# A change to a kernel

A Trainium2 kernel in Tile. Each change is traced through the code before it is run; then its result is given, and at the end why.

## The inputs

From the reference program:

~~~python
D_MODEL = 1024
BATCH = 1
SEQ = 512
DEPTH = 1
ATTN_HEADS = D_MODEL // 256
ATTN_HEAD_DIM = 64
ATTN_V_DIM = 2 * ATTN_HEAD_DIM
ATTN_QK_WIDTH = ATTN_HEADS * 2 * ATTN_HEAD_DIM
ATTN_V_WIDTH = ATTN_HEADS * ATTN_V_DIM
Q_BLOCK = 128
NEG_INF = -1e30
REL_BUCKETS = 32
REL_MAX_DISTANCE = 128
SSM_GROUP_CH = 16
SSM_WIDTH = D_MODEL // 2
SSM_GROUPS = SSM_WIDTH // SSM_GROUP_CH
SSM_STATE = 64
SSM_DT_MIN = 1e-3
SSM_DT_MAX = 1e-1
SSM_EIG_MAX_RE = -1e-4
N_BRANCHES = 2
SPLIT_Q = ATTN_QK_WIDTH
SPLIT_K = SPLIT_Q + ATTN_QK_WIDTH
SPLIT_V = SPLIT_K + ATTN_V_WIDTH
SPLIT_U = SPLIT_V + SSM_WIDTH
IN_WIDTH = SPLIT_U + N_BRANCHES * D_MODEL
MOE_GROUPS = 4
MOE_EXPERTS_PER_GROUP = 8
MOE_EXPERTS = MOE_GROUPS * MOE_EXPERTS_PER_GROUP
MOE_TOP_K = 2
MOE_D_FF = D_MODEL // 2
MOE_BLOCK = 256
NORM_EPS = 1e-6
SUBLN_EPS = 1e-5
kernel_name = 'hybrid_diffattn_s5_hiermoe_block'
~~~

The reference program's inputs, by name, type and shape:

~~~text
x: float32 [1, 512, 1024]
c: float32 [1, 1024]
w_ada: float32 [1, 1024, 6144]
b_ada: float32 [1, 6144]
norm1_g: float32 [1, 1024]
w_in: float32 [1, 1024, 4096]
rel_bias: float32 [32, 4]
lambda_q1: float32 [1, 64]
lambda_k1: float32 [1, 64]
lambda_q2: float32 [1, 64]
lambda_k2: float32 [1, 64]
subln_g: float32 [1, 128]
ssm_lambda_re: float32 [1, 32, 64]
ssm_lambda_im: float32 [1, 32, 64]
ssm_log_step: float32 [1, 32]
ssm_b_re: float32 [1, 32, 64, 16]
ssm_b_im: float32 [1, 32, 64, 16]
ssm_c_re: float32 [1, 32, 16, 64]
ssm_c_im: float32 [1, 32, 16, 64]
ssm_d: float32 [1, 32, 16]
w_glu: float32 [1, 512, 1024]
w_proj_attn: float32 [1, 512, 1024]
w_proj_ssm: float32 [1, 512, 1024]
w_out: float32 [1, 1024, 1024]
norm2_g: float32 [1, 1024]
w_router_group: float32 [1, 1024, 4]
b_router_group: float32 [1, 4]
w_router_expert: float32 [1, 4, 1024, 8]
b_router_expert: float32 [1, 4, 8]
w_expert_in: float32 [1, 32, 1024, 1024]
w_expert_out: float32 [1, 32, 512, 1024]
final_g: float32 [1024]
~~~

## The kernel

This version passes the check below. Parts that the changes do not touch are left out, as marked.

~~~python
import math
from contextlib import ExitStack
from itertools import zip_longest
import concourse.bass as bass
import concourse.tile as tile
from concourse import mybir
from concourse._compat import with_exitstack
F32 = mybir.dt.float32
F32R = mybir.dt.float32r
BF16 = mybir.dt.bfloat16
I32 = mybir.dt.int32
AF = mybir.ActivationFunctionType
OP = mybir.AluOpType
AX = mybir.AxisListType
PSUM = bass.MemoryType.PSUM
DRAM = bass.MemoryType.DRAM
T, D = 512, 1024
KC = D // 128
NT = T // 128
NE = 32
CAP = 64
H = 4
NST = 16
# ... lines 24 to 27 left out
C3 = TWO_PI - C1 - C2
INV_2PI = 1.0 / TWO_PI
LAMBDA_INIT = 0.8 - 0.6 * math.exp(-0.3 * 0)
SUBLN_EPS = 1e-5
LN2_HI = 0.693359375
LN2_LO = math.log(2.0) - LN2_HI
NWS = 4
NWH = 4
RING = 17
NMA, NXT, NMB, NW = 1, 4, 6, 8
B1, B2 = [1.8] * 8, [1.2] * 8
# ... lines 39 to 46 stand in the diff
NCST = 824
def _ap(t, off, pat):
    a = t[:] if not isinstance(t, bass.AP) else t
    return bass.AP(tensor=a.tensor, offset=a.offset + off, ap=pat)
@with_exitstack
def hybrid_block(ctx: ExitStack, tc: tile.TileContext, x, cols, cst, ada_a, ada_b, b_rows, bc_rows, lamv, relb,
                 onehot, units, rw, rb, bpad, cpad, w_ein, w_eout, out):
    nc = tc.nc
    V, S, G, TE = nc.vector, nc.scalar, nc.gpsimd, nc.tensor
    per = ctx.enter_context(tc.tile_pool(name="per", bufs=1))
    psum = ctx.enter_context(tc.tile_pool(name="psum", bufs=1, space=PSUM))
    dram = ctx.enter_context(tc.tile_pool(name="dram", bufs=1, space=DRAM))
    def bank(i, shape=(128, 512), name=None):
        return psum.tile(list(shape), F32, tag=f"b{i}", name=name or f"bank{i}")
    p1 = ExitStack()
    late = p1.enter_context(tc.tile_pool(name="late", bufs=1))
    split = p1.enter_context(tc.tile_pool(name="split", bufs=1))
    early = p1.enter_context(tc.tile_pool(name="early", bufs=1))
    mid = p1.enter_context(tc.tile_pool(name="mid", bufs=1))
    def t1(tag, shape, dt=F32, name=None):
        pool = late if tag[:-1] == "tmp" else mid if tag[:-1] in ("BT", "CT", "sgA", "xs") else early
        return pool.tile(list(shape), dt, tag=tag, name=name or tag)
    kept = [None]
    def emit(o, f):
        if kept[0] is None:
            return f()
        kept[0].append((0.1 + math.prod(o.shape[1:]) / 960, f))
    def tt(o, a, b, op, eng=None):
        return emit(o, lambda: (eng or V).tensor_tensor(o, a, b, op=op))
    def ts(o, a, s1, op0, s2=None, op1=None, eng=None):
        return emit(o, lambda: (eng or V).tensor_scalar(o, a, s1, s2, op0=op0, **({"op1": op1} if op1 is not None else {})))
    def stt(o, a, s, b, op0, op1, **k):
        return emit(o, lambda: V.scalar_tensor_tensor(o, a, s, b, op0=op0, op1=op1, **k))
    def in_steps(stages):
        for fs in stages:
            ops = []
            for f in fs:
                kept[0] = []
                f()
                ops.append(kept[0])
# ... lines 87 to 91 left out
    def f32(a):
        return a.bitcast(F32)
    colt = per.tile([128, NCOL], F32, name="colt")
    nc.sync.dma_start(colt, cols)
    xs = [per.tile([128, D], F32, name=f"X{i}", tag=f"X{i}") for i in range(NT)]
    for i in range(NT):
        nc.sync.dma_start(xs[i], x[i * 128:(i + 1) * 128, :])
    cstt = per.tile([128, NCST], F32, name="cstt")
    ident = colt[:, COL["ident"]:COL["ident"] + 128]
    iota = cstt[:, 0:512]
    i64 = cstt[:, CST["i64"]:CST["i64"] + 64]
    def col(name, n=1, off=0):
        return colt[:, COL[name] + off:COL[name] + off + n]
    def const(name, v, dt=F32, shape=(128, 1)):
        t = per.tile(list(shape), dt, name=name)
        V.memset(t, v)
# ... lines 108 to 113 left out
    def load(u):
        if u not in wst:
            wst[u] = mid.tile([128, 1024], F32, tag="WS", bufs=NWS, name=f"ws{u}")
            nc.sync.dma_start(wst[u], units[u])
    def unit_parts(u):
        load(u)
        st = wst[u]
        if u >= 44:
            v = st.rearrange("p (k f) -> p k f", k=2)
            tt(v, v, gate1[0][:, None, 512 * (u >= 48):512 * (u >= 48) + 512].to_broadcast([128, 2, 512]), OP.mult, eng=G)
        hi = split.tile([128, 1024], F32R, tag="WH", bufs=NWH, name=f"wh{u}")
        lo = split.tile([128, 1024], F32R, tag="WL", bufs=NWH, name=f"wl{u}")
        wu[u] = [(hi[:, 512 * q:512 * q + 512], lo[:, 512 * q:512 * q + 512]) for q in range(2)]
        return (lambda: S.activation(hi, st, AF.Copy) if u else V.tensor_copy(hi, st)), lambda: tt(lo, st, f32(hi), OP.subtract)
# ... lines 128 to 141 left out
    def mm3(o, w, xx, start, stop, w_first=True):
        wh, wl = w
        xh, xl = xx
        prs = ((wh, xh), (wh, xl), (wl, xh))
        for i, (a, b) in enumerate(prs):
            if not w_first:
                a, b = b, a
            TE.matmul(o, a, b, start=start and i == 0, stop=stop and i == 2)
    def mm3x(o, st, mv, start, stop):
        (sh, sl), (mh, ml) = st, mv
        for i, (a, b) in enumerate(((sh, mh), (sh, ml), (sl, mh))):
            TE.matmul(o, a, b, start=start and i == 0, stop=stop and i == 2)
# ... lines 154 to 156 left out
    V.tensor_copy(c32, cact[:, :, None].to_broadcast([128, KC, 32]))
    def pair(shape=(128, 2, 512), name="pair"):
        return psum.tile(list(shape), F32, tag="b23", name=name)
    def two(i, name):
        if i == 0:
            return [bank(0, name=name), bank(1, name=name)]
# ... lines 163 to 165 left out
    names = ("lr", "st", "mag", "ang", "k", "r", "ar", "sn", "cs", "are", "aim", "fh", "fl", "f4h", "f4l", "den", "nr",
             "cor", "coi", "t0", "t1", "mag4", "c1i", "c2r", "c2i", "c3r", "c3i", "c4r", "c4i", "t2", "t3")
    P_ = {n: prm[:, i] for i, n in enumerate(names)}
    lre, lim, lst = col("lre", NST), col("lim", NST), col("ls", NST)
    ki = early.tile([128, NST], I32, name="ki")
    def exp_(o, v, k, r):
        ts(r, v, -87.0, OP.max, 88.0, OP.min)
        ts(k, r, 1.0 / math.log(2.0), OP.mult, MAGIC, OP.add)
        ts(k, k, -MAGIC, OP.add)
        stt(r, k, -LN2_HI, r, OP.mult, OP.add)
        stt(r, k, -LN2_LO, r, OP.mult, OP.add)
        ts(o, r, 1.0 / 5040, OP.mult)
        for f in (720, 120, 24, 6, 2, 1):
            stt(o, o, 1.0 / f, r, OP.add, OP.mult)
        ts(ki, k, 127.0, OP.add)
        ts(ki, ki, 23, OP.logical_shift_left)
# ... lines 182 to 187 left out
    def params_a():
        p = P_
        ts(p["lr"], lre, -1e-4, OP.min)
        return [[lambda: exp_(p["st"], lst, p["k"], p["t1"]), lambda: den_(p)], [lambda: mag_(p), lambda: range_(p)]]
    def range_(p):
        tt(p["ang"], lim, p["st"], OP.mult)
        src, k = p["ang"], p["sn"]
        for _ in range(2):
            ts(k, src, INV_2PI, OP.mult, MAGIC, OP.add)
            ts(k, k, -MAGIC, OP.add)
# ... lines 198 to 201 left out
        ts(p["r"], p["r"], 3.1415925, OP.min, -3.1415925, OP.max)
# ... lines 203 to 260 left out
    def scale_x(c0, c1, act=False):
# ... lines 262 to 266 left out
    BE = [[], []]
# ... lines 268 to 283 left out
    def setup_b(half):
        for tg in (("gate2", "xs1"), ("X2", "X3"))[half]:
            pool = mid if tg == "xs1" else per
            BE[half].append(pool.tile([128, NST // 2, 4, 32], F32, tag=tg, name="BE"))
# ... lines 288 to 290 left out
        c0 = t1("AD0", [128, 2, 512], name="c0")
# ... lines 292 to 313 left out
            g = per.tile([128, 4, 4, 32], F32, tag=("P0", "rt")[c], name="G") if half else t1(f"v{2 + c}", [128, 4, 4, 32], name="G")
# ... lines 315 to 322 left out
    def table(c):
        tmp = t1(f"tmp{c % 2}", [128, 2, 4, 128], name="tabtmp")
        ph, kk = tmp[:, 0], tmp[:, 1]
# ... lines 326 to 407 left out
        S.activation(hT(k)[0], xTp[k], AF.Identity, scale=g, bias=s_)
        S.activation(hfs[k], xTp[k], AF.Identity, scale=g, bias=s_)
# ... lines 410 to 474 left out
        S.activation(qT[h], ps, AF.Copy, scale=0.125)
# ... lines 476 to 480 left out
        return bank(flip[0], name=name)
    def in_chunk(b0):
        ps = abank()
# ... lines 484 to 488 left out
        ps = in_chunk(48 + 8 * m)
# ... lines 490 to 495 left out
        ps = [bank(b, name="vps") for b in (0, 1, 5, 6)]
# ... lines 497 to 511 left out
        ps = abank()
# ... lines 513 to 519 left out
    c0 = setup_c()
# ... lines 521 to 525 left out
    def ssm_rotate(c):
# ... lines 527 to 533 left out
        cs, sn = cosT[c], sinT[c]
# ... lines 535 to 549 left out
    def ssm_back(c, z):
# ... lines 551 to 554 left out
        cs, sn = cosT[c], sinT[c]
# ... lines 556 to 609 left out
    def ada_unit(i):
# ... lines 611 to 616 left out
        for j in range(4):
            TE.matmul(mvb[r][32 * j:32 * j + 32], c32[:, k], st[:, 256 * j:256 * j + 256], start=k == 0, stop=k == KC - 1,
                      skip_group_check=True)
# ... lines 620 to 632 left out
        ps = bank(5 + j, (4, 320), "tvp")
# ... lines 634 to 669 left out
        kd[h] = part_tile(("gate2", "X0")[h % 2], [128, 2, T], "kd")
        kl[h] = part_tile(("P0", "rt")[h % 2], [128, T], "kl")
# ... lines 672 to 681 left out
    def attn_scores(h, qb):
# ... lines 683 to 687 left out
        ps = two(1, "sc")
        for m in range(2):
            r = slice(64 * m, 64 * m + 64)
            cs = slice(128 * qb, 128 * qb + 128)
# ... lines 692 to 731 left out
        S.activation(yah[h], tpf, AF.Copy, scale=g08)
# ... lines 733 to 794 left out
    xs = [per.tile([128, D], F32, name=f"x1_{i}", tag=f"X{i}") for i in range(NT)]
# ... lines 796 to 811 left out
    for i in range(4):
        m2s = []
        for m in (2 * i, 2 * i + 1):
# ... lines 815 to 825 left out
            m2s.append(m2)
        for j in range(2):
            cs = slice(256 * i + 128 * j, 256 * i + 128 * j + 128)
            v = m2s[j].rearrange("p (i t) -> p i t", t=128)
            S.activation(mh[:, :, cs], v, AF.Copy, scale=0.5)
            stt(ml[:, :, cs], v, 0.5, f32(mh[:, :, cs]), OP.mult, OP.subtract)
    rwt = late.tile([128, KC, 36], F32, name="rwt")
    nc.sync.dma_start(rwt, rw)
    crow = late.tile([128, 36], F32, name="crow")
    nc.sync.dma_start(crow, _ap(rb, 0, [[0, 128], [1, 36]]))
    ubf = late.tile([128, 128], BF16, name="ubf")
    V.tensor_copy(ubf, cstt[:, CST["ustr"]:CST["ustr"] + 128])
    Msum = [per.tile([128, NE], BF16, name=f"Ms{i}") for i in range(NT)]
    Rm = per.tile([128, NT, NE], F32, name="Rm")
    Cw = per.tile([128, NT, NE], F32, name="Cw")
    cwt = per.tile([128, NT, NE // 2, 6], F32R, name="cwt")
# ... lines 842 to 858 left out
    h2h, h2l, xg_ = ([None] * NT for _ in range(3))
    def n_(i, j):
        return nx[:, i, j:j + 1]
    def inv_norm(i, s_):
        v, y, t = n_(i, 4), n_(i, 5), n_(i, 6)
        S.activation(t, s_, AF.Sqrt, bias=eps6, scale=1.0 / D)
        ts(v, s_, 1.0 / D, OP.mult, 1e-6, OP.add)
        V.reciprocal(y, t)
# ... lines 867 to 870 left out
    def rank_of(rk, v, n, g, tri):
        sh_ = [128, g, n, n]
        d, e = (late.tile(sh_, BF16, tag=f"{a}{n}", name=a) for a in ("gt", "eq"))
        tt(d, v[:, :, None, :].to_broadcast(sh_), v[:, :, :, None].to_broadcast(sh_), OP.subtract)
        tri = tri[:, None].to_broadcast(sh_)
# ... lines 876 to 880 left out
        stt(e2, d2, 0.0, t2, OP.is_equal, OP.mult)
        stt(d2, d2, 0.0, e2, OP.is_gt, OP.add)
        V.tensor_reduce(rk, d, axis=AX.X, op=OP.add)
    def x1_part(i, c0, n, ps):
        cs = slice(c0, c0 + n)
        tt(xs[i][:, cs], xs[i][:, cs], ps, OP.add)
        if c0 == 0 and i == NT - 1:
            xg_[i] = t1("tmp0", [128, D], name="xg")
            tt(xg_[i][:, cs], xs[i][:, cs], g2s[:, cs], OP.mult, eng=G)
        elif c0:
            if i < NT - 1:
                xg_[i] = per.tile([128, D], F32, tag="gate2", name="xg")
                tt(xg_[i][:, :T], xs[i][:, :T], g2s[:, :T], OP.mult, eng=G)
            tt(xg_[i][:, cs], xs[i][:, cs], g2s[:, cs], OP.mult)
        S.activation(ps, xs[i][:, cs], AF.Square, accum_out=n_(i, 1 if c0 else 0))
        if c0:
            tt(n_(i, 0), n_(i, 0), n_(i, 1), OP.add)
        if c0 + n == D:
            inv_norm(i, n_(i, 0))
    def mtile(k, i):
        ks = slice(128 * k, 128 * k + 128)
        return mh[:, i, ks], ml[:, i, ks]
    turned, nturn, last = {}, [0], []
    def turn(src_, key):
        nturn[0] ^= 1
        tp = bank(7, (128, 4, 128), "h2tp") if nturn[0] else pair((128, 8, 128), "h2tp")
        n = src_.shape[1] // 128
        for k in range(n):
            TE.transpose(tp[:, k], src_[:, 128 * k:128 * k + 128], ident)
        turned[key] = late.tile([128, 4, 128], F32, tag="hf", bufs=2, name="h2T")
        S.copy(turned[key][:, :n], tp[:, :n])
    def logits(lp, key, c0, n, start=True, stop=True):
        for k in range(n // 128):
            TE.matmul(lp, turned[key][:, k], rwt[:, c0 // 128 + k], start=start and k == 0, stop=stop and k == n // 128 - 1,
                      skip_group_check=True)
    P0 = per.tile([128, NT, 2, CAP], F32R, tag="P0", name="P0")
    lp4 = bank(6, (128, NT + 1, 72), "lp4")
    lps = [lp4[:, i, :36] for i in range(NT + 1)]
    def stage_t(i, c0=0, n=T):
        turn(xg_[i][:, c0:c0 + n], (i, c0))
    def stage_l(i, c0=None, n=T):
        L = La[:, i]
        if c0 is None:
            for q in range(2):
                logits(lps[i], (i, T * q), T * q, T, q == 0, q == 1)
            stt(L, lps[i], n_(i, 7), crow, OP.mult, OP.add)
        else:
            logits(lps[i], (i, c0), c0, n)
            if c0 == 0:
                V.tensor_copy(L, lps[i])
                return
            tt(L, L, lps[i], OP.add)
            if c0 + n < D:
                return
            stt(L, L, n_(i, 7), crow, OP.mult, OP.add)
        rank_of(rk32[:, i], L[:, 4:36].rearrange("p (g e) -> p g e", e=8), 8, 4, tri8)
        rk4 = late.tile([128, 1, 4], F32, tag="rk4", name="rk4")
        rank_of(rk4, L[:, None, 0:4], 4, 1, tri4)
        ts(oga[:, i], rk4[:, 0], 0.0, OP.is_equal)
        stt(Ma[:, i], rk32[:, i], 2.0, oga[:, i][:, :, None].to_broadcast([128, 4, 8]), OP.is_lt, OP.mult)
    def stage_h(i):
        h2f = xg_[i]
        h2h[i], h2l[i] = mh[:, i], ml[:, i]
        for q in range(2):
            cs = slice(512 * q, 512 * q + 512)
            if i < NT - 1:
                stt(h2f[:, cs], h2f[:, cs], n_(i, 7), sh2[q], OP.mult, OP.add)
            else:
                S.activation(h2f[:, cs], h2f[:, cs], AF.Copy, scale=n_(i, 7))
                tt(h2f[:, cs], h2f[:, cs], sh2[q], OP.add, eng=G)
        for q in range(2):
            cs = slice(512 * q, 512 * q + 512)
            S.copy(h2h[i][:, cs], h2f[:, cs])
            if i < NT - 1 or q == 0:
                tt(h2l[i][:, cs], h2f[:, cs], f32(h2h[i][:, cs]), OP.subtract, eng=G)
    def stage_r(i):
        M = Ma[:, i].rearrange("p g e -> p (g e)")
        rp = lp4[:, i, 36:68]
        TE.matmul(rp, ubf, M, start=True, stop=i == 0, skip_group_check=True)
        if i:
            TE.matmul(rp, obf, Msum[i - 1], start=False, stop=True, skip_group_check=True)
        stt(Rm[:, i], M, -1000.0, rp, OP.mult, OP.add)
        p0 = tt(P0[:, i], i64[:, None, :].to_broadcast([128, 2, CAP]), Rm[:, i, 0:2, None].to_broadcast([128, 2, CAP]),
                OP.is_equal)
        if i == NT - 1:
            with tc.issue_after(p0.ins):
                tt(h2l[i][:, T:], xg_[i][:, T:], f32(h2h[i][:, T:]), OP.subtract)
        if i:
# ... lines 969 to 978 stand in the diff
            return zz[:, j][:, :, None].to_broadcast([128, NT, n])
        V.tensor_reduce(zz[:, 0], lg, axis=AX.X, op=OP.max)
        tt(e4, lg, z3(0, 4), OP.subtract)
        S.activation(e4, e4, AF.Exp)
        V.tensor_reduce(zz[:, 1], e4, axis=AX.X, op=OP.add)
        ogb = oga[:, :, :, None].to_broadcast([128, NT, 4, 8])
        stt(o1.rearrange("p t (g e) -> p t g e", e=8), rk32, 0.0, ogb, OP.is_equal, OP.mult)
        tt(o2, Ma2, o1, OP.subtract)
        for j, o in ((0, o1), (1, o2)):
            tt(Cw, La[:, :, 4:36], o, OP.mult)
            V.tensor_reduce(zz[:, 2 + j], Cw, axis=AX.X, op=OP.add)
# ... lines 990 to 992 left out
        V.reciprocal(zz[:, 6], zz[:, 5])
# ... lines 994 to 998 left out
        hi = cwt[:, :, :, 0:4:2]
        V.tensor_copy(hi, c4)
        tt(cwt[:, :, :, 1:4:2], c4, f32(hi), OP.subtract)
        V.tensor_copy(cwt[:, :, :, 4:6], cstt[:, CST["tok"]:CST["tok"] + 2 * NT].rearrange("p (t b) -> p t b", b=2)[
            :, :, None, :].to_broadcast([128, NT, NE // 2, 2]))
        cnt = bank(6, (128, NE), "cnt")
        TE.matmul(cnt, obf, Msum[NT - 1], start=True, stop=True)
        V.tensor_reduce(cf, cnt, axis=AX.X, op=OP.max)
        V.tensor_copy(ci, cf)
    cf = per.tile([128, 1], F32, name="cf")
    ci = per.tile([128, 1], I32, name="ci")
    for q in range(2):
        turn(sh2[q], q)
# ... lines 1012 to 1018 stand in the diff
              (2, 3): [(t_, 1, T)], (2, 4): [(t_, 1)], (2, 5): [(r_, 0)], (2, 7): [(l_, 1), (h_, 1)],
              (3, 2): [(x_, 0)], (3, 4): [(t_, 2, T)], (3, 6): [(r_, 1), (t_, 2)], (3, 10): [(l_, 2), (h_, 2)],
              (3, 12): [(t_, 3, T, 256)],
              (3, 15): [(x_, 1), (l_, 3, T, 256), (t_, 3, 768, 256), (r_, 2), (l_, 3, 768, 256), (h_, 3), (x_, 2), (r_, 3),
                        (x_, 3)]}
    with tc.manual_schedule(engines={mybir.EngineType.PE}):
        po = two(0, "po") + two(1, "po")
        for k in range(KC):
            if k % 2 == 0:
                ahead(44 + k // 2)
# ... lines 1029 to 1033 left out
            x1_part(i, 0, T, po[i])
        for i in range(NT):
            ps = bank((5, 0, 1, 0)[i], name="po2")
            n = T if i < 3 else 256
            for s_ in range(KC * T // n):
                k, c0 = s_ % KC, n * (s_ // KC)
                if c0 and k == 0:
                    ps = bank(1, name="po2")
                mm3x(ps[:, c0:c0 + n], mtile(k, i), [w[:, c0:c0 + n] for w in unit(48 + k // 2)[k % 2]], k == 0, k == KC - 1)
                if k == KC - 1:
                    x1_part(i, T + c0, n, ps[:, c0:c0 + n])
# ... lines 1045 to 1051 stand in the diff
    NP = NE // 2
    ring = {}
    nring = [-1]
    def slot(name, n=None, t=F32):
        if n is None:
            n = nring[0] = nring[0] + 1
        return p2r.tile([128, 2, D], t, tag=f"r{FREED[n % RING]}", name=name)
    def fetch(p):
        if p >= NP or p in ring:
            return
        def rows(p, w, k0, k1):
            for k in range(k0, k1):
                t = slot("w")
                nc.sync.dma_start(t, w[2 * p:2 * p + 2, 128 * k:128 * k + 128].rearrange("e p f -> p e f"))
                ring[p].append(t)
        ring[p] = []
        rows(p, w_ein, 0, KC)
        if p < NP - 2:
            rows(p, w_eout, 0, 4)
            return
        z = ring[p + 1] = []
        free.append(nring[0] + 1)
        rows(p + 1, w_ein, 0, 4)
        rows(p, w_eout, 0, 4)
        rows(p + 1, w_ein, 4, KC)
        w = w_eout[2 * p + 2:2 * p + 4].rearrange("e (k p) c -> p (e k) c", p=128)
        for q in range(3):
            t = slot("w").rearrange("p e (k c) -> p (e k) c", c=256)
            nc.sync.dma_start(t, w[:, :, 256 * q:256 * q + 256])
            z.append(t.rearrange("p (e k) c -> p e k c", e=2))
        for c0 in (768, 896):
            t = slot("w")[:, 0].rearrange("p (k c) -> p k c", c=128)
            nc.sync.dma_start(t, w[:, :, c0:c0 + 128])
            z.append(t.rearrange("p (e k) c -> p e k c", e=2))
    free = []
    disp = {}
    def halves(dst, src_):
        n = dst.shape[1] // 2
        last[:] = [e(dst[:, n * j:n * j + n], src_[:, n * j:n * j + n]) for j, e in enumerate((V.tensor_copy, S.copy))]
    def xpose(dst, src_, n, b, fast=False):
        for q in range(0, n, 4):
            tp = bank(b + (q // 4) % 2, (128, 4, 128), "xtp")
            for k in range(4):
                TE.transpose(tp[:, k], src_[:, 128 * (q + k):128 * (q + k) + 128], ident)
            if fast:
# ... lines 1097 to 1134 stand in the diff
        tt(a, a, hid[1], OP.mult)
        return a
    def act_turn(a):
        hT_ = p2.tile([128, 4, 128], F32, tag="hT", name="hT")
        xpose(hT_, a, 4, 7)
        return hT_
    def weigh(p, yb, q, tiles=None):
        yf, yh, yl = tiles or (p2.tile([128, 512], t, tag=a, name=a) for a, t in (("yf", F32), ("yh", F32R), ("yl", F32R)))
        stt(yf, yb, disp[p][0][:, 6:7], gate2[:, 512 * q:512 * q + 512], OP.mult, OP.mult)
        S.copy(yh, yf)
        tt(yl, yf, f32(yh), OP.subtract)
        return yh, yl
    def give_mm(p, y, i, ps):
        for w, a in enumerate(y):
            PT = disp[p][1][:, 128 * i:128 * i + 128]
            TE.matmul(ps, PT if len(y) == 2 else f32(PT), a, start=w == 0, stop=w == len(y) - 1)
    def add(i, c0, ps):
        v = xs[i][:, c0:c0 + ps.shape[1]]
        tt(v, v, ps, OP.add)
    def give(p, y, i, q, b):
# ... lines 1155 to 1164 stand in the diff
            for e in range(2):
                TE.matmul(yb[q][64 * e:64 * e + 64], hT_[:, f, 64 * e:64 * e + 64],
                          ring[p][8 + f][:, e, 512 * q:512 * q + 512], start=f == 0, stop=f == 3,
                          skip_group_check=True)
    def overflow():
        cov = p2.tile([128, NT, NE], F32, tag="P", name="cov")
        ts(cov, Rm, CAP - 1000.0, OP.is_ge)
        tt(cov, cov, Cw, OP.mult)
        covd = dram.tile([NE, 128, NT], F32, name="covd")
        for i in range(NT):
            nc.sync.dma_start(covd[:, :, i].rearrange("e p -> p e"), cov[:, i])
        with tc.For_i(0, NE) as e:
# ... lines 1177 to 1186 stand in the diff
                    nc.sync.dma_start(w, w_ein[bass.ds(e, 1), 256 * kq:256 * kq + 256].rearrange("e (k p) f -> p (e k) f", p=128))
# ... lines 1188 to 1194 stand in the diff
                    w = slot("ow", free[0] + fq)
                    nc.sync.dma_start(w, w_eout[bass.ds(e, 1), 256 * fq:256 * fq + 256].rearrange("e (k p) f -> p (e k) f", p=128))
                    for kk in range(2):
                        f = 2 * fq + kk
                        for q in range(2):
                            TE.matmul(yb[q], hT_[:, f], w[:, kk, 512 * q:512 * q + 512], start=f == 0, stop=f == 3)
                for q in range(2):
                    cs = slice(512 * q, 512 * q + 512)
                    yf = p2.tile([128, 512], F32, tag="yf", name="oyf")
                    stt(yf, yb[q], cv[:, i:i + 1], gate2[:, cs], OP.mult, OP.mult)
                    tt(xs[i][:, cs], xs[i][:, cs], yf, OP.add)
    for i in range(RING):
        p2r.tile([128, 2, D], F32, tag=f"r{i}", name="low")
    ctx.enter_context(tc.manual_schedule(engines={mybir.EngineType.SP, mybir.EngineType.PE}))
    fetch(0)
    fetch(1)
    gate2 = per.tile([128, D], F32, tag="gate2", name="gate2")
    fg = [per.tile([128, 512], F32, tag=a, name="fg") for a in ("P0", "rt")]
    def to_all(dst, r, q):
        ps = bank(6 + q, name="row")
        for j in range(4):
# ... lines 1216 to 1223 stand in the diff
        if p:
# ... lines 1225 to 1272 stand in the diff
          weigh(NP - 2, yb[1], 1, [slot("y1", free[0] + i, t)[:, 0, :512] for i, t in enumerate((F32, F32R, F32R))])]
# ... lines 1274 to 1280 stand in the diff
    a = slot("sa", free[0] + 3)[:, 0, :512]
    hT_ = slot("hT", free[0] + 4)[:, 0, :512].rearrange("p (k c) -> p k c", c=128)
    S.activation(a, hid[0], AF.Silu)
    for j in range(2):
        tt(a[:, 256 * j:256 * j + 256], a[:, 256 * j:256 * j + 256], hid[1][:, 256 * j:256 * j + 256], OP.mult)
    pl = [bank(4 + j, name="cb") for j in range(2)]
    for j in range(2):
        give_mm(NP - 2, ys[1], 2 + j, pl[j])
    for j in range(2):
        tp = bank((7, 6)[j], (128, 4, 128), "xtp")[:, :2]
        for k in range(2):
            TE.transpose(tp[:, k], a[:, 256 * j + 128 * k:256 * j + 128 * k + 128], ident)
# ... lines 1293 to 1298 stand in the diff
    PIECES = ((0, 256), (256, 256), (512, 256), (768, 128), (896, 128))
    fo = [slot("fo", free[0] + (3, 5, 8, 9)[i]) for i in range(NT)]
    yfs, yhl = slot("yf", free[0] + 6), slot("y", free[0] + 7, F32R)
    yp, ys, wide = {}, {}, {}
    nxf = nx.rearrange("p a b -> p (a b)")
    v4, y4, t4 = (nxf[:, 20 + 4 * j:24 + 4 * j] for j in range(3))
    def piece(q):
        c0, n = PIECES[q]
        yp[q] = bank(q % 2, name="yq")[:, :n]
        for f in range(4):
            for e in range(2):
                TE.matmul(yp[q][64 * e:64 * e + 64], hT_[:, f, 64 * e:64 * e + 64], ring[NP - 1][8 + q][:, e, f],
                          start=f == 0, stop=f == 3, skip_group_check=True)
        ys[q] = [yfs[:, 0, c0:c0 + n]]
        stt(ys[q][0], yp[q], disp[NP - 1][0][:, 6:7], gate2[:, c0:c0 + n], OP.mult, OP.mult)
        if q < 3:
            ys[q] += [yhl[:, j, c0:c0 + n] for j in range(2)]
            S.copy(ys[q][1], ys[q][0])
    def second_part(q):
        yf, yh, yl = ys[q]
        tt(yl, yf, f32(yh), OP.subtract)
        ys[q] = [yh, yl]
    def to_tokens(qs_, i):
        for q in qs_:
# ... lines 1323 to 1325 left out
            elif q == 2:
                wide[2, i] = bank(4 + i, name="cb")
            give_mm(NP - 1, ys[q], i, wide[q][:, i] if q < 2 else wide[2, i][:, c0 - 512:c0 - 512 + n])
# ... lines 1329 to 1331 left out
    def square(q, i):
        cs = slice(256 * q, 256 * q + (256 if q < 2 else 512))
        S.activation(fo[i][:, 1, cs], xs[i][:, cs], AF.Square, accum_out=nxf[:, 4 * q + i:4 * q + i + 1])
    def root(i):
        S.activation(t4[:, i:i + 1], nxf[:, 8 + i:9 + i], AF.Sqrt, bias=v4[:, i:i + 1], scale=1.0 / D)
    def inverse(i):
        v, y, t = (a[:, i:i + 1] for a in (v4, y4, t4))
        emit(y, lambda: V.reciprocal(y, t))
        stt(v, nxf[:, 8 + i:9 + i], 1.0 / D, v, OP.mult, OP.add)
# ... lines 1341 to 1343 left out
    def finish(i):
        r_ = y4[:, i:i + 1]
        S.activation(fo[i][:, 0, :512], fo[i][:, 0, :512], AF.Copy, scale=r_)
        stt(fo[i][:, 0, 512:], xs[i][:, 512:], r_, fg[1], OP.mult, OP.mult)
# ... lines 1348 to 1370 left out
    for i in range(NT):
        square(1, i)
        tt(fo[i][:, 0, :512], xs[i][:, :512], fg[0], OP.mult, eng=G)
    piece(3)
    piece(4)
    for i in range(NT):
        to_tokens((2, 3, 4), i)
        if i == 0:
            ts(v4, nxf[:, 0:4], 1.0 / D, OP.mult, 1e-6, OP.add)
            stt(v4, nxf[:, 4:8], 1.0 / D, v4, OP.mult, OP.add)
            add_square(2, 0)
            root(0)
        elif i < 3:
# ... lines 1384 to 1394 left out
def _layout(inputs):
    import numpy as np
    g = {k: np.asarray(v) for k, v in inputs.items()}
    f = np.float32
    L = {}
    L["x"] = g["x"][0]
    wa = g["w_ada"][0].reshape(KC, 128, 6, 4, 256)
    ba = g["b_ada"][0].reshape(6, D)
    def colv(v):
        return v.reshape(-1, 128).T
    def states(v):
        return v.reshape(NST, 2, 64).transpose(1, 2, 0).reshape(128, NST)
    sel = np.zeros((128, 2), f)
    for j in range(4):
        sel[32 * j, j // 2] = 1
    L["cols"] = np.concatenate([
        colv(g["c"][0]), colv(ba[1]), colv(ba[0]), colv(g["norm1_g"][0]), g["subln_g"][0][:, None],
        states(g["ssm_lambda_re"][0]), states(g["ssm_lambda_im"][0]),
        states(np.repeat(g["ssm_log_step"][0][:, None], 64, 1)), g["ssm_d"][0].reshape(4, 128).T, np.eye(128, dtype=f), sel], 1)
    iot = np.arange(512, dtype=f)
    tok = np.zeros((128, NT, 2), f)
    tok[:, :, 0] = np.arange(128)[:, None] + 128 * np.arange(NT)[None] + 1
    tok = tok.reshape(128, 2 * NT)
    L["cst"] = np.concatenate([
        np.tile(iot, (128, 1)), np.triu(np.ones((128, 128), f), 1),
        np.tile(np.tril(np.ones((8, 8), f), -1).reshape(1, 64), (128, 1)),
        np.tile(np.tril(np.ones((4, 4), f), -1).reshape(1, 16), (128, 1)), np.tile(iot[:64] - 1000, (128, 1)), tok,
        np.tile(np.eye(32, dtype=f), (4, 1))], 1)
    a = wa[:, :, [1, 0]]
    L["ada_a"] = a.reshape(2, 4, 128, 2, KC, 128).transpose(4, 0, 2, 1, 3, 5).reshape(2 * KC, 128, 4, 2, 128)
    L["ada_b"] = wa[:, :, 2:].transpose(2, 0, 1, 3, 4).reshape(32, 128, 1024)
    L["b_rows"] = ba[2:]
    L["bc_rows"] = np.stack([g["norm2_g"][0], g["final_g"]])
    L["lamv"] = np.stack([g["lambda_q1"][0], g["lambda_k1"][0], g["lambda_q2"][0], g["lambda_k2"][0]])
    L["relb"] = np.concatenate([g["rel_bias"], np.ones((1, H), f)], 0)
    i = np.arange(640)
    dist = 511 - i
    n = np.maximum(dist, 0)
    lr = np.log(np.maximum(n, 1).astype(f) / f(16)) / f(math.log(8))
    large = np.minimum(16 + (lr * f(16)).astype(np.int32), 31)
    bkt = np.where(n < 16, n, large)
    oh = np.zeros((33, 640), f)
    oh[bkt[dist >= 0], i[dist >= 0]] = 1
    oh[32, dist < 0] = -1e30
    L["onehot"] = oh
    w = g["w_in"][0].reshape(KC, 128, 4096)
# ... lines 1441 to 1444 left out
    g0 = np.concatenate([u, q[:, :, :256]], 2)
    for kc in range(KC):
        for m in range(6):
            blocks.append(g0[kc, :, 128 * m:128 * m + 128])
    def bym(mat):
        for m in range(mat.shape[2] // 128):
            for kc in range(mat.shape[0]):
                blocks.append(mat[kc, :, 128 * m:128 * m + 128])
    bym(q[:, :, 256:])
    bym(k)
    for kc in range(KC):
        for j in range(4):
            blocks.append(v[kc, :, 128 * j:128 * j + 128])
    bym(ga)
    wg = g["w_glu"][0].reshape(4, 128, 1024)
    for m in range(4):
        for off in (512, 0):
            for kc in range(4):
                blocks.append(wg[kc, :, off + 128 * m:off + 128 * m + 128])
    pa = g["w_proj_attn"][0].reshape(4, 128, 1024)
    pss = g["w_proj_ssm"][0].reshape(4, 128, 1024)
    for m in range(8):
        for mat in (pa, pss):
            for kc in range(4):
                blocks.append(mat[kc, :, 128 * m:128 * m + 128])
    wo = g["w_out"][0].reshape(KC, 128, 1024)
    for half in range(2):
        for kc in range(KC):
            for j in range(4):
                blocks.append(wo[kc, :, 512 * half + 128 * j:512 * half + 128 * j + 128])
    L["units"] = np.stack(blocks).reshape(52, 8, 128, 128).transpose(0, 2, 1, 3).reshape(52, 128, 1024)
    r = np.concatenate([g["w_router_group"][0], g["w_router_expert"][0].transpose(1, 0, 2).reshape(D, NE)], 1)
    L["rw"] = r.reshape(KC, 128, 36).transpose(1, 0, 2)
    L["rb"] = np.concatenate([g["b_router_group"][0], g["b_router_expert"][0].reshape(NE)])[None]
    bp = np.zeros((2, 2, 64, NST, 2, 16), f)
    cp = np.zeros((2, 2, 64, NST, 2, 16), f)
    for n_, (bm, cm) in enumerate((("ssm_b_re", "ssm_c_re"), ("ssm_b_im", "ssm_c_im"))):
        bb = g[bm][0].reshape(NST, 2, 64, 16)
        cc = g[cm][0].reshape(NST, 2, 16, 64)
        for j in range(2):
            bp[n_, j, :, :, j] = bb[:, j].transpose(1, 0, 2)
            cp[n_, j, :, :, j] = cc[:, j].transpose(2, 0, 1)
    L["bpad"] = bp.reshape(2, 128, 512).transpose(1, 0, 2)
    L["cpad"] = cp.reshape(2, 128, 512).transpose(1, 0, 2)
    L["w_ein"] = g["w_expert_in"][0]
    L["w_eout"] = g["w_expert_out"][0]
    return {k: np.ascontiguousarray(v) for k, v in L.items()}
def kernel(**inputs):
    import numpy as np
    import concourse.bacc as bacc
    from concourse.bass_utils import run_bass_kernel_spmd
    arrays = _layout(inputs)
    nc = bacc.Bacc("TRN2", target_bir_lowering=False, num_devices=1, dynamic_dma_scratch_size=1024)
    args = [nc.dram_tensor(k, a.shape, mybir.dt.from_np(a.dtype), kind="ExternalInput").ap() for k, a in arrays.items()]
    o = nc.dram_tensor("out", (T, D), F32, kind="ExternalOutput").ap()
    with tile.TileContext(nc, schedule_with_timeline_sim=True) as tc:
        hybrid_block(tc, *args, o)
    r = run_bass_kernel_spmd(nc, [arrays], core_ids=[0])
    return r.results[0]["out"].reshape(1, T, D)
~~~

## The check

Each version is built for the chip and then run in the instruction-level simulator with its race detector on. The run must end, and the outputs must be finite and agree with the reference within bounds. A version can fail by a data race, a semaphore race, a deadlock, NaN or inf, wrong values, a read of memory that it has not written, or a refusal by the build. The simulator fills memory that was never written with NaN and refuses most reads of bytes that still belong to an earlier tile. Tile gives a tile its slot at its first write; tiles of one tag take their slots in the order in which the code first writes them, while other ready work may be reordered; a deadlock over slots is found when the kernel is built.

## Change 1, to the kernel above

~~~diff
--- before.py
+++ after.py
@@ -39,8 +39,7 @@
 UNITS = {0: 1, 1: 2, 2: 3, 4: 4, 5: 5, 7: 6}
 FREED = [*range(4, 17), 0, 1, 2, 3]
 FA, FB, F0 = 4, 4, 8
-XG = {0: 0, 1: 1, 3: 2, 5: 3}
-GIVE = [(), (), (0, ), (1, ), (2, 3), (4, ), (5, ), (6, 7)]
+GIVE = {2: (0, 1, 2, 3), 5: (4, 5, 6, 7)}
 COL = {"c": 0, "bada": 8, "g1": 24, "subg": 32, "lre": 33, "lim": 49, "ls": 65, "dsk": 81, "ident": 85, "sel": 213}
 NCOL = 215
 CST = {"iota": 0, "ustr": 512, "tri": 640, "tri4": 704, "i64": 720, "tok": 784, "m32": 792}
@@ -969,10 +968,9 @@
             tt(Msum[i], Msum[i - 1], M, OP.add)
         else:
             V.tensor_copy(Msum[i], M)
-    def xg_mm(xg, P, i, order=((0, 0), (0, 1), (1, 0), (1, 1))):
-        for q, w in order:
-            TE.matmul(xg[q], P[:, i].rearrange("p a b -> p (a b)"), (h2h, h2l)[w][i][:, 512 * q:512 * q + 512],
-                      start=i == 0 and w == 0, stop=i == NT - 1 and w == 1)
+    def xg_mm(o, P, k, i, w, start):
+        TE.matmul(o, (h2h, h2l)[w][i][:, 128 * k:128 * k + 128], P[:, i].rearrange("p a b -> p (a b)"), start=start,
+                  stop=i == NT - 1 and w == 1, skip_group_check=True)
     def weights():
         lg = La[:, :, 0:4]
         def z3(j, n):
@@ -1012,7 +1010,9 @@
         logits(lps[NT], q, T * q, T)
         tt(crow, crow, lps[NT], OP.add)
     def stage_x(i):
-        xg_mm(xg0, P0, i, ((0, 0), (1, 0), (0, 1), (1, 1)))
+        for w in range(2):
+            for k in range(KC):
+                xg_mm(xg0[k // 4][:, k % 4], P0, k, i, w, i == w == k % 4 == 0)
     t_, l_, r_, h_, x_ = stage_t, stage_l, stage_r, stage_h, stage_x
     beside = {(0, 7): [(t_, 3)], (1, 1): [(l_, 3, 0)],
               (1, 3): [(t_, 0, T)], (1, 4): [(t_, 0)], (1, 7): [(l_, 0), (h_, 0)],
@@ -1045,7 +1045,7 @@
                 for f, *a in beside.get((i, s_), ()):
                     f(*a)
             if i == 0:
-                xg0 = [bank(4 + q, name="xg") for q in range(2)]
+                xg0 = [bank(4 + q, (128, 4, 128), name="xg") for q in range(2)]
     p1.close()
     p2 = ctx.enter_context(tc.tile_pool(name="p2", bufs=1, reuse_waits="tile"))
     p2r = ctx.enter_context(tc.tile_pool(name="p2r", bufs=1, reuse_waits="tile"))
@@ -1097,38 +1097,44 @@
                 halves(dst[:, q:q + 4], tp)
             else:
                 (S.copy if q else V.tensor_copy)(dst[:, q:q + 4], tp)
-    def chosen(p):
-        if p == 0:
-            return P0
-        P = p2.tile([128, NT, 2, CAP], F32R, tag="P", name="P")
-        tt(P, i64[:, None, None, :].to_broadcast([128, NT, 2, CAP]),
-           Rm[:, :, 2 * p:2 * p + 2, None].to_broadcast([128, NT, 2, CAP]), OP.is_equal)
+    def chosen(p, n):
+        P = p2.tile([128, NT, 2 * n, CAP], F32R, tag="P", name="P")
+        tt(P, i64[:, None, None, :].to_broadcast([128, NT, 2 * n, CAP]),
+           Rm[:, :, 2 * p:2 * p + 2 * n, None].to_broadcast([128, NT, 2 * n, CAP]), OP.is_equal)
         return P
-    def rows_out(xg, fast=False):
-        xsb = p2.tile([128, D], F32, tag="xsb", name="xsb")
-        for q in range(2):
-            if fast:
-                halves(xsb[:, 512 * q:512 * q + 512], xg[q])
-            else:
-                (S.copy if q else V.tensor_copy)(xsb[:, 512 * q:512 * q + 512], xg[q])
-        return xsb
-    def rows_turn(xsb, fast=False):
-        xT = p2.tile([128, KC, 128], F32, tag="xT", name="xT")
-        xpose(xT, xsb, KC, 6, fast)
-        return xT
-    def places(p, P):
+    xT, held, left = {}, {}, ["x0", "x1", "x2", "x3"]
+    def x_half(p, h):
+        held[p, h] = left.pop(0)
+        xT[p, h] = p2.tile([128, 4, 128], F32, tag=held[p, h], name="xT")
+        return xT[p, h]
+    def gather(ps, P, h, between=None):
+        n, per_bank = len(ps), 4 // len(ps)
+        to = [x_half(p, h) for p in ps]
+        for k0 in range(0, 4, per_bank):
+            xg = bank(4 + k0 // per_bank, (128, per_bank, 128 * n), name="xg")
+            for kk in range(per_bank):
+                for i in range(NT):
+                    for w in range(2):
+                        xg_mm(xg[:, kk], P, 4 * h + k0 + kk, i, w, i == w == 0)
+                if between and kk == per_bank // 2 and (per_bank == 4 or k0 == 2):
+                    between()
+            for j in range(n):
+                (V.tensor_copy, S.copy)[(j + k0 // per_bank) % 2](to[j][:, k0:k0 + per_bank], xg[:, :, 128 * j:128 * j + 128])
+    def places(p, P, j=0):
         ix = bank(6, (128, 6), "ix")
         for i in range(NT):
-            TE.matmul(ix, P[:, i].rearrange("p a b -> p (a b)"), cwt[:, i, p], start=i == 0, stop=i == NT - 1)
-        ws = p2.tile([128, 8], F32, tag="ws", bufs=3, name="ws")
+            TE.matmul(ix, P[:, i, 2 * j:2 * j + 2].rearrange("p a b -> p (a b)"), cwt[:, i, p], start=i == 0, stop=i == NT - 1)
+        ws = p2.tile([128, 8], F32, tag="ws", bufs=4, name="ws")
         V.tensor_copy(ws[:, 0:6], ix)
         for e in range(2):
             r = slice(64 * e, 64 * e + 64)
             tt(ws[r, 6:7], ws[r, 2 * e:2 * e + 1], ws[r, 2 * e + 1:2 * e + 2], OP.add)
         ts(ws[:, 7:8], ws[:, 4:5], -1.0, OP.add)
-        PT = p2.tile([128, T], F32R, tag="PT", bufs=2, name="PT")
-        ts(PT, iota, ws[:, 7:8], OP.is_equal)
-        disp[p] = (ws, PT)
+        disp[p] = [ws]
+    def back(p, PT=None):
+        PT = PT or p2.tile([128, T], F32R, tag="PT", name="PT")
+        ts(PT, iota, disp[p][0][:, 7:8], OP.is_equal)
+        disp[p].append(PT)
     def act(hid):
         a = p2.tile([128, 512], F32, tag="yf", name="sa")
         S.activation(a, hid[0], AF.Silu)
@@ -1155,10 +1161,10 @@
         ps = bank(b, name="cb")
         give_mm(p, y, i, ps)
         add(i, 512 * q, ps)
-    def hid_mm(p, hid, xT, k):
+    def hid_mm(p, hid, k):
         for q in range(2):
             for e in range(2):
-                TE.matmul(hid[q][64 * e:64 * e + 64], xT[:, k, 64 * e:64 * e + 64], ring[p][k][:, e, 512 * q:512 * q + 512],
+                TE.matmul(hid[q][64 * e:64 * e + 64], xT[p, k // 4][:, k % 4, 64 * e:64 * e + 64], ring[p][k][:, e, 512 * q:512 * q + 512],
                           start=k == 0, stop=k == KC - 1, skip_group_check=True)
     def yb_mm(p, yb, hT_, f):
         for q in range(2):
@@ -1177,10 +1183,10 @@
             cv = p2.tile([128, NT], F32, tag="cv", name="cv")
             nc.sync.dma_start(cv, covd[bass.ds(e, 1)].rearrange("e p t -> p (e t)"))
             for i in range(NT):
-                xsb = slot("oxs", free[0] + 2)[:, 0]
+                xs_ = slot("oxs", free[0] + 2)
+                xsb, oxT = xs_[:, 0], xs_[:, 1].rearrange("p (k c) -> p k c", c=128)
                 tt(xsb, f32(h2h[i]), f32(h2l[i]), OP.add)
-                xT = p2.tile([128, KC, 128], F32, tag="xT", name="oxT")
-                xpose(xT, xsb, KC, 6)
+                xpose(oxT, xsb, KC, 6)
                 hid = [bank(q, name="ohid") for q in range(2)]
                 for kq in range(4):
                     w = slot("ow", free[0] + kq % 2)
@@ -1188,7 +1194,7 @@
                     for kk in range(2):
                         k = 2 * kq + kk
                         for q in range(2):
-                            TE.matmul(hid[q], xT[:, k], w[:, kk, 512 * q:512 * q + 512], start=k == 0, stop=k == KC - 1)
+                            TE.matmul(hid[q], oxT[:, k], w[:, kk, 512 * q:512 * q + 512], start=k == 0, stop=k == KC - 1)
                 hT_ = act_turn(act(hid))
                 yb = [bank(4 + q, name="oyb") for q in range(2)]
                 for fq in range(2):
@@ -1216,8 +1222,8 @@
             TE.matmul(ps[:, 128 * j:128 * j + 128], ident[0:16, 8 * r + 4 * q + j:8 * r + 4 * q + j + 1].to_broadcast([16, 128]), rows16,
                       start=True, stop=True, skip_group_check=True)
         S.copy(dst, ps)
-    xT = rows_turn(rows_out(xg0, True), True)
-    P = P0
+    for h in range(2):
+        halves(x_half(0, h), xg0[h])
     for p in range(NP - 1):
         fetch(p)
         fetch(p + 1)
@@ -1225,48 +1231,49 @@
             ys = [weigh(p - 1, yb[q], q) for q in range(2)]
         hid = [bank(q, name="hid") for q in range(2)]
         for k in range(KC):
-            hid_mm(p, hid, xT, k)
-            if p:
-                for n in GIVE[k]:
-                    give(p - 1, ys[n // 4], n % 4, n // 4, (4 if p < NP - 2 else 6) + n % 2)
-            if p == NP - 2 and k in XG:
-                if k == 0:
-                    P = chosen(p + 1)
-                    xg = [bank(4 + q, name="xg") for q in range(2)]
-                xg_mm(xg, P, XG[k])
-        if p == NP - 2:
-            xsb = rows_out(xg, True)
+            hid_mm(p, hid, k)
+            for n in GIVE.get(k if p < NP - 2 or k < 5 else k - 2, ()) if p else ():
+                give(p - 1, ys[n // 4], n % 4, n // 4, 4 + n % 4)
         a = act(hid)
+        left += [held[p, h] for h in range(2)]
         if p == 0:
             with tc.issue_after(last[0].ins), tc.issue_after(last[1].ins):
                 weights()
-                P = chosen(1)
+                P = chosen(1, 2)
             places(0, P0)
-        if p < NP - 2:
-            if p:
-                P = chosen(p + 1)
-            xg = [bank(4 + q, name="xg") for q in range(2)]
-            for i in range(NT):
-                if i == 2:
-                    hT_ = act_turn(a)
-                xg_mm(xg, P, i)
-            places(p + 1, P)
-            xsb = rows_out(xg)
+        turned_ = []
+        def act_turned():
+            turned_.append(act_turn(a))
+        if p == 0:
+            gather((1, 2), P, 0, act_turned)
+            gather((1, 2), P, 1)
+            places(1, P, 0)
+            places(2, P, 1)
+        elif p < NP - 3:
+            if p % 2:
+                P = chosen(p + 2, 2)
+                gather((p + 2, p + 3), P, 0, act_turned)
+            else:
+                gather((p + 1, p + 2), P, 1, act_turned)
+            places(p + 2, P, 1 - p % 2)
+        elif p == NP - 3:
+            P = chosen(NP - 1, 1)
+            gather((NP - 1, ), P, 0, act_turned)
+            gather((NP - 1, ), P, 1)
+            places(NP - 1, P)
         else:
-            places(p + 1, P)
-            xT = rows_turn(xsb, True)
-            hT_ = act_turn(a)
+            act_turned()
+        hT_, = turned_
+        back(p)
         for q in range(2 * (p < 2)):
             to_all(fg[q] if p else gate2[:, 512 * q:512 * q + 512], p, q)
         yb = two(1, "yb")
         if p < NP - 2:
             for f in range(4):
                 yb_mm(p, yb, hT_, f)
-                if f == 0:
-                    xT = rows_turn(xsb)
     hid = [bank(q, name="hid") for q in range(2)]
     for k in range(4):
-        hid_mm(NP - 1, hid, xT, k)
+        hid_mm(NP - 1, hid, k)
     for f in range(4):
         yb_mm(NP - 2, yb, hT_, f)
     ys = [weigh(NP - 2, yb[0], 0),
@@ -1274,7 +1281,7 @@
     ctx.enter_context(tc.manual_schedule(engines={mybir.EngineType.SP, mybir.EngineType.PE, mybir.EngineType.DVE,
                                                   mybir.EngineType.Activation}))
     for k in range(4, KC):
-        hid_mm(NP - 1, hid, xT, k)
+        hid_mm(NP - 1, hid, k)
         if k < KC - 1:
             for n in ((0, 1), (2, 3), (4, 5))[k - 4]:
                 give(NP - 2, ys[n // 4], n % 4, n // 4, 4 + n % 2)
@@ -1293,6 +1300,7 @@
         (V.tensor_copy, S.copy)[j](hT_[:, 2 * j:2 * j + 2], tp)
     for j in range(2):
         add(2 + j, 512, pl[j])
+    back(NP - 1, slot("PT", free[0] + 10, F32R)[:, 0, :512])
     ov = nc.values_load(ci[0:1, 0:1], min_val=0, max_val=2 * T)
     with tc.If(ov > CAP):
         overflow()
~~~

### Trace

1. Hunks in order.
 - Constants: `XG` goes; `GIVE` becomes a dict.
 - `xg_mm`: h2 becomes the stationary operand and `P` the moving one, one output `o` per chunk `k`.
 - `stage_x`: 16 matmuls per `i` into `xg0`, banks 4 and 5, now shaped (128, 4, 128).
 - `chosen(p, n)`: `P` for n pairs. `rows_out` and `rows_turn` go. `x_half` and `gather` use tags `x0`..`x3` and banks 4 and 5. `places` takes `j`; `ws` has 4 buffers. `back` makes `PT`, now one buffer.
 - `hid_mm` reads `xT[p, k // 4]`. The overflow path takes `oxT` from the second half of its ring slot.
 - The main loop is rewired, and the tail adds `back(NP - 1, slot("PT", free[0] + 10, F32R)...)`.

2. Matmul shapes. `(h2h, h2l)[w][i][:, 128 * k:128 * k + 128]` is [128 tokens, 128 features] and `P[:, i]` flattened is [128 tokens, 128n]. The product is [128 features, 128n places], which is the transposed layout `hid_mm` needs: its stationary operand is `xT[p, k // 4][:, k % 4, 64 * e:64 * e + 64]`, contracted over features. Both operands of `xg_mm` are F32R tiles whose writers are unchanged in kind. Orientation and operand types agree.

3. Do the four chunks sharing an `xg0` bank keep their sums? The start is `i == w == k % 4 == 0`, a chained comparison, so it is true only at i=0, w=0, k=0 (bank 4) and k=4 (bank 5). At i=0, w=0, k=1 start is false. The Trainium skill's PSUM page says a starting matmul clears the bits over its whole bank, and a later matmul without the flag overwrites where the bit is clear. So k=1..3 overwrite first, and w=1 and i=1..3 add. The last, i=3, w=1, k=7, adds. TensorE writes land in issue order per the same page, and PE is manually scheduled. No stale bit enters the sum.

4. In `gather` the start is `i == w == 0` for each kk, so kk=1 clears the bits that kk=0 set in the same bank. Does kk=0 lose anything? Its eight matmuls (4 i by 2 w) have all been issued by then, and clearing touches bits, not data. For n=2, `per_bank` is 2 and the tile (128, 2, 256) is 512 fp32, exactly one bank; k0=0 uses bank 4 and k0=2 uses bank 5. For n=1 the tile is (128, 4, 128) in bank 4, and the second call waits for the first call's copy through the tag. The data survive.

5. `between` runs when `kk == per_bank // 2`. For n=2 it needs kk=1 and k0=2: once. For n=1 it is kk=2 of k0=0: once, and only the h=0 call passes it. `act_turned` thus appends once, p = 14 calls it directly, and `hT_, = turned_` unpacks one element for every p. Its transposes use bank 7, apart from 4 and 5.

6. Tags `x0`..`x3` by hand.
 - Before the loop: (0,0)=x0, (0,1)=x1.
 - p=0 adds x0, x1 to [x2, x3]; the gathers give (1,0)=x2, (2,0)=x3, (1,1)=x0, (2,1)=x1.
 - p=1 returns x2, x0; these become (3,0) and (4,0). p=2 returns x3, x1; these become (3,1) and (4,1).
 - p=11 gathers (13,0) and (14,0); p=12 gathers (13,1) and (14,1). p=13 returns two and fills both halves of 15.
 Each reuse follows `hid_mm` of the returned pair on PE, and every half exists before its reader. The list is never popped empty, and no PE wait points forward.

7. `chosen` and `places`. p=0: `chosen(1, 2)` covers experts 2..5, and `places(1, P, 0)`, `places(2, P, 1)` take columns 0:2 and 2:4. p=1: `chosen(3, 2)`, then `places(3, P, 0)`; p=2 keeps that `P` and calls `places(4, P, 1)`. p=12 gives `places(14, P, 1)`; p=13 uses `Rm` columns 30:32. Each new `P` follows the last reader of the old one on PE.

8. `ws`, four slots: 0, 1, 2 at p=0, 3 at p=1, 4 at p=2 in slot 0. The last reader of `ws` 0 is `weigh(0)` at the head of p=1. `ws` 15 at p=13 replaces 11, last read at p=12. The rotation holds.

9. `PT` with one buffer: could `back(p)` destroy `PT` of p-1 under its gives? Gives of p-1 are issued in the k loop of iteration p, and `back(p)` comes after that loop. The dictionary fires all eight: k=2 and k=5 normally; at p=14, k=2 fires the first four, k=5 and 6 map to 3 and 4 (nothing), and k=7 maps to 5. Banks 4..7 repeat for n=4..7 behind the `add` of n=0..3. `yh` and `yl` of q=1 wait for gives 0..3, which PE issues before give 4. No cycle appears.

10. The last `PT`. In `fetch(14)`, `free[0]` is the number after the eight input slots. Numbers +0..+3 hold `w_ein` 15 k=0..3, +4..+7 `w_eout` 14, +8..+11 `w_ein` 15 k=4..7. So +10 is `ring[15][6]`, last read by `hid_mm(15, hid, 6)`, ahead of `back`. Printed later uses are +3, +5, +8, +9, +6, +7; overflow uses +0, +1, +2. Lines 1348 to 1370 are left out, so another use of +10 there cannot be excluded. `disp[15][0]` was written at p=13, and `disp[15][1]` exists before `give_mm(NP - 1, ...)`.

11. `halves(x_half(0, h), xg0[h])` splits four chunks into two and two and refreshes `last`, which the `issue_after` pair needs. V and S read one bank, but Tile orders same-bank accesses by two engines. Overflow: `xs_` is [128, 2, 1024]; half 0 is the source and half 1 rearranged is 8 by 128, so they are disjoint and written before the matmuls.

12. Space in `p2`, per partition. Removed: `xsb` 4096, `xT` 4096, `P` 2048, `PT` 2 by 2048, 14336 in all. Added: four halves 8192, `P` 4096, `PT` 2048, again 14336. `ws` gains one buffer of 32 bytes. The ring alone is 139264 and the full sum rests on unprinted tiles, so only those 32 bytes remain open.

13. Weighing: the riskiest new access is the shared-bank accumulation of `stage_x`, closed by the single start at `k % 4 == 0`; next is the `PT` in slot +10, closed by `hid_mm` k=6 before it. No fault follows from the printed lines. The forecast is a pass, with small residual risk from 32 bytes of space and the unprinted tail.

Verdict before the run: it passes the check (chance of passing: 85 in 100).

### Result

The version passed the check. It also gave the right result on a Trainium2 chip.

## Why change 1 passed

A near version deadlocked:

~~~text
DeadlockException: Deadlock detected!
Tile ow_7228 (needed by I-7181, BassTileConditionalBlock from kernel.py::1302) is waiting for a slot of tag 'r11' of pool 'p2r' (bufs=1); all of that tag's slots are held by y1_7092.
If the tiles on a line above must be live at the same time, raise bufs= for their tag or give some of them another tag.
  line 1509, in kernel: with tile.TileContext(nc, schedule_with_timeline_sim=True) as tc:
~~~

From that version to this one (the hunks that bear on the fault; 5 others are left out):

~~~diff
--- before.py
+++ after.py
@@ -969,6 +969,6 @@
         else:
             V.tensor_copy(Msum[i], M)
-    def xg_mm(o, P, k, i, w):
-        TE.matmul(o, (h2h, h2l)[w][i][:, 128 * k:128 * k + 128], P[:, i].rearrange("p a b -> p (a b)"), start=i == 0 and w == 0,
+    def xg_mm(o, P, k, i, w, start):
+        TE.matmul(o, (h2h, h2l)[w][i][:, 128 * k:128 * k + 128], P[:, i].rearrange("p a b -> p (a b)"), start=start,
                   stop=i == NT - 1 and w == 1, skip_group_check=True)
     def weights():
@@ -1013,5 +1013,5 @@
         for w in range(2):
             for k in range(KC):
-                xg_mm(xg0[k // 4][:, k % 4], P0, k, i, w)
+                xg_mm(xg0[k // 4][:, k % 4], P0, k, i, w, i == w == k % 4 == 0)
     t_, l_, r_, h_, x_ = stage_t, stage_l, stage_r, stage_h, stage_x
     beside = {(0, 7): [(t_, 3)], (1, 1): [(l_, 3, 0)],
@@ -1176,35 +1177,37 @@
         ts(cov, Rm, CAP - 1000.0, OP.is_ge)
         tt(cov, cov, Cw, OP.mult)
-        covd = dram.tile([NP, 2, 128, NT], F32, name="covd")
+        covd = dram.tile([NE, 128, NT], F32, name="covd")
         for i in range(NT):
-            nc.sync.dma_start(covd[:, :, :, i].rearrange("q e p -> p (q e)"), cov[:, i])
-        with tc.For_i(0, NP) as pr:
-            for e in range(2):
-                cs_ = slice(D * e, D * e + D)
-                cv = p2.tile([128, NT], F32, tag="cv", name="cv")
-                nc.sync.dma_start(cv, covd[bass.ds(pr, 1), e].rearrange("q p t -> p (q t)"))
-                for i in range(NT):
-                    xs_ = slot("oxs", free[0] + 2)
-                    xsb, oxT = xs_[:, 0], xs_[:, 1].rearrange("p (k c) -> p k c", c=128)
-                    tt(xsb, f32(h2h[i]), f32(h2l[i]), OP.add)
-                    xpose(oxT, xsb, KC, 6)
-                    hid = [bank(q, name="ohid") for q in range(2)]
-                    for k in range(KC):
-                        w = slot("ow", free[0] + k // 2 % 2)[:, k % 2]
-                        nc.sync.dma_start(w, w_ein[bass.ds(pr, 1), k, :, cs_].rearrange("q p f -> p (q f)"))
+            nc.sync.dma_start(covd[:, :, i].rearrange("e p -> p e"), cov[:, i])
+        with tc.For_i(0, NE) as e:
+            cv = p2.tile([128, NT], F32, tag="cv", name="cv")
+            nc.sync.dma_start(cv, covd[bass.ds(e, 1)].rearrange("e p t -> p (e t)"))
+            for i in range(NT):
+                xs_ = slot("oxs", free[0] + 2)
+                xsb, oxT = xs_[:, 0], xs_[:, 1].rearrange("p (k c) -> p k c", c=128)
+                tt(xsb, f32(h2h[i]), f32(h2l[i]), OP.add)
+                xpose(oxT, xsb, KC, 6)
+                hid = [bank(q, name="ohid") for q in range(2)]
+                for kq in range(4):
+                    w = slot("ow", free[0] + kq % 2)
+                    nc.sync.dma_start(w, w_ein[bass.ds(e, 1), 256 * kq:256 * kq + 256].rearrange("e (k p) f -> p (e k) f", p=128))
+                    for kk in range(2):
+                        k = 2 * kq + kk
                         for q in range(2):
-                            TE.matmul(hid[q], oxT[:, k], w[:, 512 * q:512 * q + 512], start=k == 0, stop=k == KC - 1)
-                    hT_ = act_turn(act(hid))
-                    yb = [bank(4 + q, name="oyb") for q in range(2)]
-                    for f in range(4):
-                        w = slot("ow", free[0] + f // 2 % 2)[:, f % 2]
-                        nc.sync.dma_start(w, w_eout[bass.ds(pr, 1), f, :, cs_].rearrange("q p f -> p (q f)"))
+                            TE.matmul(hid[q], oxT[:, k], w[:, kk, 512 * q:512 * q + 512], start=k == 0, stop=k == KC - 1)
+                hT_ = act_turn(act(hid))
+                yb = [bank(4 + q, name="oyb") for q in range(2)]
+                for fq in range(2):
+                    w = slot("ow", free[0] + fq)
+                    nc.sync.dma_start(w, w_eout[bass.ds(e, 1), 256 * fq:256 * fq + 256].rearrange("e (k p) f -> p (e k) f", p=128))
+                    for kk in range(2):
+                        f = 2 * fq + kk
                         for q in range(2):
-                            TE.matmul(yb[q], hT_[:, f], w[:, 512 * q:512 * q + 512], start=f == 0, stop=f == 3)
-                    for q in range(2):
-                        cs = slice(512 * q, 512 * q + 512)
-                        yf = p2.tile([128, 512], F32, tag="yf", name="oyf")
-                        stt(yf, yb[q], cv[:, i:i + 1], gate2[:, cs], OP.mult, OP.mult)
-                        tt(xs[i][:, cs], xs[i][:, cs], yf, OP.add)
+                            TE.matmul(yb[q], hT_[:, f], w[:, kk, 512 * q:512 * q + 512], start=f == 0, stop=f == 3)
+                for q in range(2):
+                    cs = slice(512 * q, 512 * q + 512)
+                    yf = p2.tile([128, 512], F32, tag="yf", name="oyf")
+                    stt(yf, yb[q], cv[:, i:i + 1], gate2[:, cs], OP.mult, OP.mult)
+                    tt(xs[i][:, cs], xs[i][:, cs], yf, OP.add)
     for i in range(RING):
         p2r.tile([128, 2, D], F32, tag=f"r{i}", name="low")
@@ -1274,7 +1277,6 @@
     for f in range(4):
         yb_mm(NP - 2, yb, hT_, f)
-    y1 = [slot("y1", free[0] + i, t) for i, t in enumerate((F32, F32R, F32R))]
-    ys = [weigh(NP - 2, yb[0], 0), weigh(NP - 2, yb[1], 1, [t[:, 0, :512] for t in y1])]
-    back(NP - 1, y1[1][:, 1, :512])
+    ys = [weigh(NP - 2, yb[0], 0),
+          weigh(NP - 2, yb[1], 1, [slot("y1", free[0] + i, t)[:, 0, :512] for i, t in enumerate((F32, F32R, F32R))])]
     ctx.enter_context(tc.manual_schedule(engines={mybir.EngineType.SP, mybir.EngineType.PE, mybir.EngineType.DVE,
                                                   mybir.EngineType.Activation}))
@@ -1299,4 +1301,5 @@
     for j in range(2):
         add(2 + j, 512, pl[j])
+    back(NP - 1, slot("PT", free[0] + 10, F32R)[:, 0, :512])
     ov = nc.values_load(ci[0:1, 0:1], min_val=0, max_val=2 * T)
     with tc.If(ov > CAP):
~~~

The tightest place is where the last `PT` lives. `give_mm(NP - 1, ...)` reads it after `with tc.If(ov > CAP)`, so its slot stays held across a block that Tile schedules as one unit.

The message shows what breaks this. `fetch` sets `free[0]` to 14·12+8 = 176, and 176 mod 17 = 6. With `FREED`, +0, +1 and +2 are therefore r10, r11 and r12.

The near version wrote `back(NP - 1, y1[1][:, 1, :512])`, which puts `PT` in +1 = r11. Its readers come after the block, while the block's `ow` also takes +0 and +1. The block needs r11 before it runs, and r11 is freed only after it.

Here `slot("PT", free[0] + 10, F32R)` is r3, last read by `hid_mm` at k=6 and outside `overflow`'s +0, +1 and +2. All reads of the `y1` tiles precede the If. The rule comes from the message and the slot code.

A second line also matters. The near `xg_mm` started at every k of `stage_x`, although four chunks share a bank. By the Trainium skill's PSUM page each start clears the bank's bits, so the first h2h term of chunks 0 to 2 of each bank would be overwritten by that chunk's own next matmul, at w=1 (not run). `i == w == k % 4 == 0` prevents that.

The trace in hindsight. Steps 3 and 10 decided it: the single start per bank, and `PT` at +10, behind `hid_mm` k=6 and apart from the overflow's +0, +1 and +2. Step 10 lists those slots but does not ask which tiles stay held across the If, which is what the near version got wrong. Recounted and correct: the tag rotation, the `ws` order, the give schedule, 14336 bytes each way and 139264 for the ring. Step 10 rested partly on left-out lines about +10, and step 12 on unprinted tiles; the pass settles both for the build.

To carry over. When a tile is moved into a ring slot and read after a conditional block, compute its tag and check that no tile inside the block takes the same tag. When several accumulation groups interleave in one PSUM bank on the same 32-partition quadrants, check that no matmul there but the first starts.
